# A change to a kernel

A Trainium2 kernel in Tile. Each change is traced through the code before it is run; then its result is given, and at the end why.

## The inputs

From the reference program:

~~~python
D_MODEL = 1024
BATCH = 1
SEQ = 256
DEPTH = 1
GRID_W = 64
N_Q_HEADS = 16
N_KV_HEADS = 4
HEAD_DIM = 64
ROPE_THETA = 10000.0
Q_BLOCK = 128
SSD_EXPAND = 2
D_INNER = SSD_EXPAND * D_MODEL
SSD_HEAD_DIM = 64
N_SSD_HEADS = D_INNER // SSD_HEAD_DIM
N_SSD_GROUPS = 4
D_STATE = 128
D_CONV = 5
CHUNK = 128
D_FF = 4 * D_MODEL
EPS = 1e-6
ATTN_Q_DIM = N_Q_HEADS * HEAD_DIM
ATTN_KV_DIM = N_KV_HEADS * HEAD_DIM
CONV_DIM = D_INNER + 2 * N_SSD_GROUPS * D_STATE
D_IN_PROJ = ATTN_Q_DIM + 2 * ATTN_KV_DIM + CONV_DIM + D_INNER + 2 * N_SSD_HEADS + 2 * D_MODEL
CHUNK_2 = 64
QBLK = 128
MIX_WIDTH = D_MODEL
DIFF_QK_DIM = 64
DIFF_V_DIM = 2 * DIFF_QK_DIM
DIFF_HEADS = (MIX_WIDTH // 2) // DIFF_V_DIM
SB_DIM = 64
SB_HEADS = (MIX_WIDTH // 2) // SB_DIM
NUM_BUCKETS = 32
MAX_DISTANCE = 128
D_FF_2 = ((8 * D_MODEL + 3 * 256 - 1) // (3 * 256)) * 256
DIFF_Q_COLS = DIFF_HEADS * 2 * DIFF_QK_DIM
DIFF_V_COLS = DIFF_HEADS * DIFF_V_DIM
SB_COLS = SB_HEADS * SB_DIM
def setup_inputs(seed=0):
    out = dict(first_inputs(seed))
    for name, value in second_inputs(seed + 1).items():
        if name != "x":
            out[name + "_2"] = value
    return out
def setup_inputs(seed=0):
    import zlib
    import numpy as np
    out = dict(_drawn_inputs(seed))
    spreads = {}
    factors = {'norm1_w': 8.0,
     'norm2_w': 5.201,
     'q_norm_w': 8.0,
     'k_norm_w': 8.0,
     'conv_b': 22.338,
     'ssd_D': 200.0,
     'ssd_norm_w': 25.11,
     'q_norm_w_2': 3.34,
     'k_norm_w_2': 3.428,
     'lambda_q1_2': 8.0,
     'lambda_k1_2': 6.873,
     'lambda_q2_2': 200.0,
     'diff_out_norm_w_2': 24.036,
     'lambda_k2_2': 64.0,
     'sb_out_norm_w_2': 26.501,
     'norm2_w_2': 8.0}
    for name, (base, spread) in spreads.items():
        noise = np.random.default_rng([zlib.crc32(name.encode()), seed]).standard_normal(out[name].shape)
        drawn = base * np.exp(spread * noise) if base else spread * noise
        out[name] = __import__('jax').numpy.asarray(drawn.astype(out[name].dtype))
    for name, factor in factors.items():
        out[name] = (out[name] * factor).astype(out[name].dtype)
    return out
~~~

## The kernel

This version passes the check below. Parts that the changes do not touch are left out, as marked.

~~~python
import math
from contextlib import ExitStack
import concourse.bass as bass
import concourse.tile as tile
from concourse import mybir
from concourse._compat import with_exitstack
F32 = mybir.dt.float32
FR = mybir.dt.float32r
AF = mybir.ActivationFunctionType
ALU = mybir.AluOpType
AX = mybir.AxisListType
PSUM = bass.MemoryType.PSUM
DRAM = bass.MemoryType.DRAM
P = 128
T = 256
D = 1024
KD = D // P
EPS = 1e-6
NEG = -(2.0 ** 100)
SUB = 1024
FFT = 32
FF2T = 22
GRID_C = 12288.0
LAMBDA_INIT = 0.8 - 0.6 * math.exp(-0.3 * 0)
MANUAL = None
AHEAD, FAR = 2, 5
ADA_ATT, ADA_SSD = range(2, 8), range(0, 16, 2)
STARTM = {mybir.EngineType.PE, mybir.EngineType.Activation}
WARM = (6, 8)
MODI = (0, 1, 2, 7)
VEC = {}
_n = 0
for _name, _w in (("n1", 8), ("n2", 8), ("bada", 48), ("convw", 120), ("convb", 24), ("dtb", 1), ("alog", 1),
                  ("dskip", 16), ("ssdn", 16), ("n1b", 8), ("n2b", 8), ("qn2", 1), ("kn2", 1), ("don", 1), ("son", 1)):
    VEC[_name] = (_n, _n + _w)
    _n += _w
NVEC = _n
ROW = {}
_n = 0
for _name, _w in (("wq", 64), ("wqs", 64), ("wk", 64), ("wks", 64), ("lam", 256)):
    ROW[_name] = (_n, _n + _w)
    _n += _w
NROW = _n
CON = {}
NCON = {}
for _g, _l in (("A", (("cos", 128), ("sin", 128))),
               ("B", (("mF", 128), ("mB", 128), ("cLT", 768), ("cR", 8))),
               ("D", (("ntri", 128), ("mS", 128), ("oneh", 512)))):
    _n = 0
    for _name, _w in _l:
        CON[_name] = (_g, _n, _n + _w)
        _n += _w
    NCON[_g] = _n
def stream_widths():
    w = [256, 768, 960] + [1024, 960] * (KD - 1)
    cols = {
        "xs": 9 * KD * P, "z": 16 * KD * P, "vkq": 3 * KD * 512, "ga": 8 * KD * P, "ao": 8 * KD * P,
        "gs": 8 * KD * P, "so": 8 * 16 * P, "wo": 8 * KD * P, "m1": FFT * KD * P, "m2": 8 * FFT * P,
        "in2": 24 * KD * P, "out2": 8 * KD * P, "gu": 2 * FF2T * KD * P, "dn": 8 * FF2T * P,
    }
    for c in cols.values():
        while c > 0:
            w.append(min(SUB, c))
            c -= w[-1]
    return w
WIDTHS = stream_widths()
NSTREAM = P * sum(WIDTHS)
class Stream:
    def __init__(self, nc, flat, pools, ahead=AHEAD, far=0):
        self.nc, self.flat = nc, flat
        self.stage_p, self.h_p, self.l_p = pools
        self.subs = []
        off = 0
        for w in WIDTHS:
            self.subs.append((off, w))
            off += P * w
        self.stage, self.ready = {}, {}
        self.nload = self.nsplit = 0
        self.cur, self.pos = -1, 0
        self.ahead, self.far = ahead, far
    def load(self, upto):
        while self.nload < min(len(self.subs), upto):
            i = self.nload
            off, n = self.subs[i]
            t = self.stage_p.tile([P, SUB], F32, tag="wst", name=f"wst{i}")
            self.nc.sync.dma_start(t[:, 0:n], self.flat[off:off + P * n].rearrange("(p c) -> p c", p=P))
            self.stage[i] = t
            self.nload += 1
    def split(self, upto):
        nc = self.nc
        while self.nsplit < min(len(self.subs), upto):
            i = self.nsplit
            self.load(i + 1)
            n = self.subs[i][1]
            t = self.stage.pop(i)
            wh = self.h_p.tile([P, SUB], FR, tag="wh", name=f"wh{i}")
            wl = self.l_p.tile([P, SUB], FR, tag="wl", name=f"wl{i}")
            nc.scalar.activation(wh[:, 0:n], t[:, 0:n], AF.Copy)
            nc.vector.tensor_tensor(wl[:, 0:n], t[:, 0:n], wh[:, 0:n].bitcast(F32), ALU.subtract)
            self.ready[i] = (wh, wl)
            self.nsplit += 1
    def next(self, cols):
        if self.cur < 0 or self.pos >= self.subs[self.cur][1]:
            self.ready.pop(self.cur, None)
            self.cur += 1
            self.pos = 0
            self.split(self.cur + 1 + self.ahead)
            self.load(self.cur + 1 + self.far)
        wh, wl = self.ready[self.cur]
        a = self.pos
        self.pos += cols
        assert self.pos <= self.subs[self.cur][1]
        return wh[:, a:a + cols], wl[:, a:a + cols]
class Gemm:
    def __init__(self, env, acts, m, evac, per=2, width=T):
        self.env, self.acts, self.m, self.evac, self.per, self.width = env, acts, m, evac, per, width
        self.i, self.ps, self.pend = 0, None, None
    def step(self):
        i, K, w = self.i, len(self.acts), self.width
        if i % self.per == 0:
            self.ps = self.env["bank"]()
        a = (i % self.per) * w
        for k in range(K):
            self.env["mm3"](self.ps[:, a:a + w], self.env["st"].next(P), self.acts[k], k == 0, k == K - 1)
        self.i += 1
        self.flush()
        if self.i % self.per == 0 or self.i == self.m:
            self.pend = (self.evac, i // self.per, self.ps)
        return self.i < self.m
    def flush(self):
        if self.pend is not None:
            f, j, ps = self.pend
            self.pend = None
            f(j, ps)
    def run(self, n=None, between=None):
        n = self.m - self.i if n is None else n
        for _ in range(n):
            self.step()
            if between is not None:
                between()
        if self.i == self.m:
            self.flush()
@with_exitstack
def build(ctx: ExitStack, tc: tile.TileContext, A, out, tap=None, upto=99):
    nc = tc.nc
    V, S, G, PE = nc.vector, nc.scalar, nc.gpsimd, nc.tensor
    if MANUAL:
        ctx.enter_context(tc.manual_schedule(engines=MANUAL))
    def taps(name, ap):
        if tap is not None and name in tap:
            nc.sync.dma_start(tap[name], ap)
    cp = ctx.enter_context(tc.tile_pool(name="cp", bufs=1))
    dr = ctx.enter_context(tc.tile_pool(name="dr", bufs=1, space=DRAM))
    stp = ctx.enter_context(tc.tile_pool(name="stp", bufs=5))
    whp = ctx.enter_context(tc.tile_pool(name="whp", bufs=4))
    wlp = ctx.enter_context(tc.tile_pool(name="wlp", bufs=4))
    fmp = ctx.enter_context(tc.tile_pool(name="fmp", bufs=44))
    wkp = ctx.enter_context(tc.tile_pool(name="wkp", bufs=8))
    wep = ctx.enter_context(tc.tile_pool(name="wep", bufs=2))
    smp = ctx.enter_context(tc.tile_pool(name="smp", bufs=12))
    psg = ctx.enter_context(tc.tile_pool(name="psg", bufs=2, space=PSUM))
    psm = ctx.enter_context(tc.tile_pool(name="psm", bufs=6, space=PSUM))
    uid = [0]
    def nm(p):
        uid[0] += 1
        return f"{p}{uid[0]}"
    def fm(dt=FR):
        return fmp.tile([P, 2, T], dt, tag="fm", name=nm("fm"))
    def wk():
        return wkp.tile([P, 512], F32, tag="wk", name=nm("wk"))
    def we():
        return wep.tile([P, 512], F32, tag="we", name=nm("we"))
    def sm(n=16):
        return smp.tile([P, 32], F32, tag="sm", name=nm("sm"))[:, 0:n]
    def gbank():
        return psg.tile([P, 512], F32, tag="g", name=nm("g"))
    def mbank():
        return psm.tile([P, 512], F32, tag="m", name=nm("m"))
    anyb = [0]
    def abank():
        anyb[0] += 1
        return gbank() if anyb[0] % 4 == 0 else mbank()
    def fl(t):
        return t.rearrange("p a t -> p (a t)")
    def b3(ap2, n, m):
        return ap2.unsqueeze(2).to_broadcast([P, n, m])
    def bc(ap, n):
        return ap.unsqueeze(1).to_broadcast([ap.shape[0], n, ap.shape[1]])
    st = Stream(nc, A["ws"], (stp, whp, wlp))
    def mm3(ps, x, y, first, last, **kw):
        (xh, xl), (yh, yl) = x, y
        PE.matmul(ps, xh, yh, start=first, stop=False, **kw)
        PE.matmul(ps, xh, yl, start=False, stop=False, **kw)
        PE.matmul(ps, xl, yh, start=False, stop=last, **kw)
    env_g = {"bank": gbank, "mm3": mm3, "st": st}
    env_a = {"bank": abank, "mm3": mm3, "st": st}
    def pairs(h, l, n):
        return [(h[k // 2][:, k % 2, :], l[k // 2][:, k % 2, :]) for k in range(n)]
    def split2(h_, l_, src):
        S.activation(h_, src, AF.Copy)
        V.tensor_tensor(l_, src, h_.bitcast(F32), ALU.subtract)
    def pin(ins):
        tc.keep_in_program_order(ins)
    def acts_set(name):
        pin(S.preload_act_table_set(name))
    crow = stp.tile([P, SUB], F32, tag="wst", name="crow")[0:1, :]
    nc.sync.dma_start(crow, A["c"])
    st0_c = ExitStack()
    st0 = st0_c.enter_context(tc.tile_pool(name="st0", bufs=7))
    xt_ = []
    for t in range(2):
        xt_.append(st0.tile([P, D], F32, tag="ada", name=f"xt{t}"))
        nc.sync.dma_start(xt_[t], A["x"][t])
    vec = cp.tile([P, NVEC], F32, name="vec")
    def vc(name, i=0, n=1):
        a = VEC[name][0]
        return vec[:, a + i:a + i + n]
    ones = cp.tile([P, P], F32, name="ones")
    V.memset(ones, 1.0)
    half = cp.tile([P, 32], F32, name="half")
    V.memset(half, -0.5)
    rt0 = cp.tile([P, 4], F32, name="rt0")
    ident = cp.tile([P, P], F32, name="ident")
    G.affine_select(ident, ones, pattern=[[1, P]], compare_op=ALU.is_equal, fill=0.0, base=0, channel_multiplier=-1)
    acts_set("silu_and_others")
    row = cp.tile([P, NROW], F32, name="row")
    con = {"A": cp.tile([P, NCON["A"]], F32, name="conA")}
    def rw(name):
        a, b = ROW[name]
        return row[:, a:b]
    def cn(name):
        g, a, b = CON[name]
        return con[g][:, a:b]
    modv = cp.tile([P, 48], F32, name="modv")
    cs = cp.tile([P, D], F32, name="cs")
    adat = {}
    def ada_load(m, pool=stp):
        adat[m] = pool.tile([P, D], F32, tag="wst" if pool is stp else "ada", name=f"ada{m}")
        nc.sync.dma_start(adat[m], A["ada"][m])
    def ada_go(m):
        t = adat.pop(m)
        V.scalar_tensor_tensor(t, t, 1.0, cs, ALU.mult, ALU.mult, accum_out=modv[:, m:m + 1])
    class Rstd:
        def __init__(self, n):
            self.n, self.acc, self.first = n, cp.tile([P, 512], F32, tag="acc", name=nm("acc")), True
        def add(self, x):
            if self.first:
                S.activation(self.acc, x, AF.Square)
            else:
                sq = we()
                S.activation(sq, x, AF.Square)
                G.tensor_tensor(self.acc, self.acc, sq, ALU.add)
            self.first = False
        def tokens(self, parts=None):
            pss = [mbank(), mbank()]
            parts = [self.acc] if parts is None else parts
            r = cp.tile([P, 2], F32, tag="rtok", bufs=2, name=nm("rtok"))
            for j, acc in enumerate(parts):
                for t in range(2):
                    for i in range(2):
                        PE.matmul(pss[t][:, 0:1], acc[:, i * T + t * P:i * T + (t + 1) * P], ones[:, 0:1],
                                  start=j == 0 and i == 0, stop=j == len(parts) - 1 and i == 1)
            for t in range(2):
                V.tensor_scalar(r[:, t:t + 1], pss[t][:, 0:1], 1.0 / self.n, EPS, ALU.mult, ALU.add)
            G.tensor_tensor(r, r, half[:, 0:2], ALU.pow)
            return r
        def finish(self, parts=None, r=None):
            r = self.tokens(parts) if r is None else r
            d = wk()[:, 0:T]
            ps = mbank()[:, 0:T]
            for t in range(2):
                V.tensor_scalar(d[:, t * P:(t + 1) * P], ident, r[:, t:t + 1], None, ALU.mult)
                PE.matmul(ps[:, t * P:(t + 1) * P], ones, d[:, t * P:(t + 1) * P], start=True, stop=True)
            o = cp.tile([P, T], F32, tag="rstd", bufs=2, name=nm("rstd"))
            S.activation(o, ps, AF.Copy)
            return o
    ada_load(0, st0)
    st.load(1)
    ada_load(1, st0)
    nc.sync.dma_start(vec, A["vec"])
    st.load(3)
    ada_load(2, st0)
    ada_load(3, st0)
    st.load(5)
    with tc.manual_schedule(engines=STARTM) if STARTM else ExitStack():
        warm = gbank()
        def warmup(n):
            for _ in range(n):
                PE.matmul(warm[:, 0:P], ones, ones, start=True, stop=True)
        warmup(WARM[0])
        psc = [mbank(), mbank()]
        for i in range(2):
            PE.matmul(psc[i], ones[0:1, :], crow[:, i * 512:(i + 1) * 512], start=True, stop=True)
        warmup(WARM[1])
        junk = [wk() for _ in range(4)]
        rt = cp.tile([P, 2], F32, name="rt")
        for i in range(2):
            S.activation(junk[i], xt_[0][:, i * 512:(i + 1) * 512], AF.Square, accum_out=rt0[:, i:i + 1])
        S.activation(cs[:, 0:512], psc[0], AF.Silu)
        S.activation(junk[2], xt_[1][:, 0:512], AF.Square, accum_out=rt0[:, 2:3])
        V.scalar_tensor_tensor(junk[3], xt_[1][:, 512:D], 1.0, xt_[1][:, 512:D], ALU.mult, ALU.mult, accum_out=rt0[:, 3:4])
        S.activation(cs[:, 512:D], psc[1], AF.Silu)
        V.tensor_tensor(rt, rt0[:, 0::2], rt0[:, 1::2], ALU.add)
        V.tensor_scalar(rt, rt, 1.0 / D, EPS, ALU.mult, ALU.add)
        G.tensor_tensor(rt, rt, half[:, 0:2], ALU.pow)
        ada_go(0)
        dg = wk()[:, 0:T]
        for t in range(2):
            V.tensor_scalar(dg[:, t * P:(t + 1) * P], ident, rt[:, t:t + 1], None, ALU.mult)
        st.split(1)
        ada_go(1)
        xr = [fm(F32) for _ in range(4)]
        pst = [mbank() for _ in range(4)]
        def turn(k):
            for i in range(2):
                for t in range(2):
                    c = 2 * k + i
                    PE.matmul(pst[k][:, i * T + t * P:i * T + (t + 1) * P], xt_[t][:, c * P:(c + 1) * P], dg[:, t * P:(t + 1) * P],
                              start=True, stop=True)
            S.activation(fl(xr[k]), pst[k], AF.Copy)
        shc = cp.tile([P, 8], F32, name="shc")
        g1c = cp.tile([P, 8], F32, name="g1c")
        b1s = cp.tile([P, 8], F32, name="b1s")
        G.tensor_scalar(b1s, vc("bada", 8, 8), 1.0, None, ALU.add)
        hh = [fm() for _ in range(4)]
        hl = [fm() for _ in range(4)]
        hk = pairs(hh, hl, 8)
        def modulate(k):
            sh, g_ = shc[:, k:k + 1], g1c[:, k:k + 1]
            G.tensor_scalar(sh, modv[:, 2 * k:2 * k + 1], vc("bada", k), None, ALU.add)
            G.tensor_scalar(g_, modv[:, 2 * k + 1:2 * k + 2], b1s[:, k:k + 1], vc("n1", k), ALU.add, ALU.mult)
            t = we()[:, 0:T]
            x_ = xr[k // 2][:, k % 2, :]
            S.activation(hk[k][0], x_, AF.Identity, bias=sh, scale=g_)
            S.activation(t, x_, AF.Identity, bias=sh, scale=g_)
            return lambda: V.tensor_tensor(hk[k][1], t, hk[k][0].bitcast(F32), ALU.subtract)
        turn(0)
        lo = modulate(0)
        st.split(2)
        lo()
        st.split(3)
        banks = [gbank() for _ in range(2)] + [mbank() for _ in range(6)]
        for k in range(KD):
            if k + 2 < KD:
                ada_load(2 * k + 4, st0)
                ada_load(2 * k + 5, st0)
                st.load(2 * k + 7)
            else:
                st.far = FAR
            for i in range(16):
                n = P if i < 15 else 64
                o = banks[i // 2][0:n, (i % 2) * T:(i % 2 + 1) * T]
                mm3(o, st.next(n), hk[k], k == 0 and i % 2 == 0, k == KD - 1, skip_group_check=True)
                if k == 0 and i in (1, 3, 5):
                    turn((i + 1) // 2)
                if k + 1 < KD and i == MODI[0]:
                    ada_go(2 * k + 2)
                if k + 1 < KD and i == MODI[1]:
                    ada_go(2 * k + 3)
                if k + 1 < KD and i == MODI[2]:
                    lo = modulate(k + 1)
                if k + 1 < KD and i == MODI[3]:
                    lo()
            if k == 3:
                nc.sync.dma_start(con["A"], A["conA"])
                nc.sync.dma_start(row, A["row"])
    st0_c.close()
    phB = ExitStack()
    bp = phB.enter_context(tc.tile_pool(name="phB", bufs=1))
    bp2 = phB.enter_context(tc.tile_pool(name="phB2", bufs=2))
    con["B"] = bp.tile([P, NCON["B"]], F32, name="conB")
    nc.sync.dma_start(con["B"], A["conB"])
    adan = [16, 16]
    def ada_step():
        if adan[0] < 48:
            ada_load(adan[0])
            adan[0] += 1
        if adan[1] < adan[0] - 1 or adan[0] == 48 and adan[1] < 48:
            ada_go(adan[1])
            adan[1] += 1
    def ada_upto(n):
        while adan[1] < n:
            ada_step()
    BC = [fm(F32) for _ in range(4)]
    XS = [fm(F32) for _ in range(8)]
    Z = [fm(F32) for _ in range(8)]
    def dest(m):
        return BC[m // 2][:, m % 2, :] if m < 8 else XS[(m - 8) // 2][:, (m - 8) % 2, :]
    def conv(m):
        ch = m + 16 if m < 8 else m - 8
        raw = dest(m)
        w = lambda i: vc("convw", 5 * ch + i)
        acc = wk()[:, 0:T]
        S.activation(acc, raw, AF.Copy, scale=w(2))
        for i in (0, 1, 3, 4):
            s = i - 2
            a, b = max(0, -s), T - max(0, s)
            V.scalar_tensor_tensor(acc[:, a:b], raw[:, a + s:b + s], w(i), acc[:, a:b], ALU.mult, ALU.add)
        return lambda: S.activation(raw, acc, AF.Silu, bias=vc("convb", ch))
    def evac_raw(ps, m, n):
        t = BC[m // 2] if m < 8 else XS[(m - 8) // 2]
        if n == 2:
            S.activation(fl(t), ps, AF.Copy)
        else:
            S.activation(t[:, m % 2, :], ps[:, 0:T], AF.Copy)
    todo, last = list(range(15)) + list(range(16, 24)) + [15], [None]
    def conv_step():
        f = last[0]
        last[0] = conv(todo.pop(0)) if todo else None
        if f:
            f()
    for b in range(8):
        evac_raw(banks[b], 2 * b, 2 if b < 7 else 1)
    dtv = cp.tile([64, T], F32, name="dtv")
    S.activation(dtv, banks[7][0:64, T:2 * T], AF.Identity, bias=vec[0:64, VEC["dtb"][0]:VEC["dtb"][1]])
    Gemm(env_g, hk, 9, lambda j, ps: evac_raw(ps, 16 + 2 * j if j < 4 else 15, 2 if j < 4 else 1)).run(between=conv_step)
    Gemm(env_g, hk, 16, lambda j, ps: S.activation(fl(Z[j]), ps, AF.Silu)).run(between=conv_step)
    while last[0]:
        conv_step()
# ... lines 420 to 426 left out
    H, F_, B_ = slice(0, 64), slice(0, 32), slice(32, 64)
    dA = [dr.tile([2, 32, 2, 384], FR, name=f"dA{q}") for q in range(2)]
    dL = [dr.tile([2, 2, 32, T], FR, name=f"dL{q}") for q in range(2)]
    def half2():
        t = fm(F32)
        return t[H, 0, :], t[H, 1, :]
    def decays():
# ... lines 434 to 465 left out
        for q in range(2):
            cum = fl(fm(F32))[H, 0:258].rearrange("p (c t) -> p c t", c=2)
            V.memset(cum[:, :, 0:1], 0.0)
            for c in range(2):
                V.tensor_tensor_scan(cum[:, c, 1:129], ones[H, :], a2[q][:, c * P:(c + 1) * P], 0.0, ALU.mult, ALU.add)
            l3 = lr[q].rearrange("p (c t) -> p c t", c=2)
            V.tensor_scalar(l3[F_], cum[F_, :, 1:129], 1.0, None, ALU.mult)
# ... lines 473 to 481 left out
            yield
            hi, lo, l2 = fl(fm())[H, 0:384], fl(fm())[H, 0:384], fm()
            split2(hi, lo, al_)
            for k, t in ((0, hi), (1, lo)):
                nc.gpsimd.dma_start(dA[q].rearrange("d h k c -> k (d h) c")[k], t)
            split2(l2[H, 0, :], l2[H, 1, :], lr[q])
# ... lines 488 to 494 left out
    mFr = bp.tile([P, 2, P], FR, name="mFr")
    idr = bp.tile([P, P], FR, name="idr")
    S.activation(idr, ident, AF.Copy)
    S.activation(mFr[:, 0, :], cn("mF"), AF.Copy)
    S.activation(mFr[:, 1, :], cn("mB"), AF.Copy)
    Rt = [bp.tile([P, 4, T], FR, name=f"R{i}") for i in range(2)]
    for i in range(2):
        V.tensor_copy(Rt[i], cn("cR")[:, 4 * i:4 * i + 4].unsqueeze(2).to_broadcast([P, 4, T]))
    LT = {}
    def load_R(g, half):
        for q in range(2):
            r0 = 32 if q == 0 else 96
            nc.gpsimd.dma_start(Rt[half][r0:r0 + 4], dL[q][:, :, 8 * g + 4 * half:8 * g + 4 * half + 4, :].rearrange("d k h c -> (d k) h c"))
    def load_LT(g):
        lt = bp2.tile([P, 2, 384], FR, tag="LT", name=f"LT{g}")
        S.activation(lt.rearrange("p d c -> p (d c)"), cn("cLT"), AF.Copy)
        for q in range(2):
            r0 = 64 * q
            nc.gpsimd.dma_start(lt[r0:r0 + 16], dA[q][:, 8 * g:8 * g + 8].rearrange("d h k c -> (h k) d c"))
        LT[g] = lt
    tabs = {}
    for q, sc in (("q", 0.125), ("k", 1.0)):
        c_, s_ = cp.tile([P, 2, 64], F32, name=f"c{q}"), cp.tile([P, 2, 64], F32, name=f"s{q}")
        V.scalar_tensor_tensor(c_, cn("cos").rearrange("p (t d) -> p t d", t=2), sc, bc(rw("w" + q), 2), ALU.mult, ALU.mult)
        V.scalar_tensor_tensor(s_, cn("sin").rearrange("p (t d) -> p t d", t=2), sc, bc(rw("w" + q + "s"), 2), ALU.mult, ALU.mult)
        tabs[q] = (c_, s_)
    def gemm_tm(pss, k0=0, k1=KD):
        for k in range(k0, k1):
            w = st.next(512)
            for t in range(2):
                mm3(pss[t], (hk[k][0][:, t * P:(t + 1) * P], hk[k][1][:, t * P:(t + 1) * P]), w, k == 0, k == KD - 1)
    def head_rstd(pss, nh, d, post=None, r=None):
        ss = sm(2 * nh)
# ... lines 528 to 556 left out
    rq = [cp.tile([P, 16], F32, name=f"rq{i}") for i in range(2)]
# ... lines 558 to 571 left out
    def q_stats(pss, half):
        head_rstd(pss, 8, 64, r=rq[half])
    def q_trans(pss, half):
        o = [rope(pss[t], 8, t, "q") for t in range(2)]
        def go():
            for i in range(2):
                qps = gbank()
                for t in range(2):
                    for a in range(2):
                        c = 2 * i + a
                        PE.transpose(qps[:, a * T + t * P:a * T + (t + 1) * P], o[t][:, c * P:(c + 1) * P], ident)
                S.activation(fl(qT[2 * half + i]), qps, AF.Copy)
        return go
# ... lines 585 to 590 left out
    for t in range(2):
        for g in range(2):
            PE.transpose(kps[:, g * T + t * P:g * T + (t + 1) * P], ko[t][:, g * P:(g + 1) * P], ident)
    S.activation(fl(kT), kps, AF.Copy)
    q_stats(ps0, 0)
# ... lines 596 to 598 left out
    GA = [fm(F32) for _ in range(4)]
# ... lines 600 to 607 left out
    def at_scores(pi):
        gp = pi // 4
        pss = [mbank(), mbank()]
        for t in range(2):
            for par in range(2):
                o = 64 * par
                PE.matmul(pss[par][:, t * T:(t + 1) * T], qT[pi // 2][o:o + 64, pi % 2, t * P:(t + 1) * P], kT[o:o + 64, gp, :],
                          start=True, stop=True)
        res = []
        for par in range(2):
# ... lines 618 to 620 left out
            nmx = sm(2)
            V.tensor_reduce(nmx, ps.rearrange("p (a k) -> p a k", a=2), AX.X, ALU.max, negate=True)
            V.tensor_tensor(nmx, nmx, r2, ALU.mult)
            p_ = wk()
# ... lines 625 to 630 left out
    def at_diag(res):
        d_ = wk()
        for par in range(2):
            rs = sm(2)
            V.reciprocal(rs, res[par][1])
            for t in range(2):
                V.tensor_scalar(d_[:, (2 * par + t) * P:(2 * par + t + 1) * P], ident, rs[:, t:t + 1], None, ALU.mult)
        return d_
    def at_turn(res, d_):
        PT = []
        for par in range(2):
            pp = mbank()
            for t in range(2):
                for kt in range(2):
                    PE.matmul(pp[:, kt * T + t * P:kt * T + (t + 1) * P], res[par][0][:, t * T + kt * P:t * T + (kt + 1) * P],
                              d_[:, (2 * par + t) * P:(2 * par + t + 1) * P], start=True, stop=True)
            w = wk()
            if par == 0:
# ... lines 649 to 653 left out
    def at_values(pi, PT):
        po = mbank()[:, 0:T]
        for kt in range(2):
            for par in range(2):
                g = 2 * (pi // 4) + par
                PE.matmul(po[64 * par:64 * par + 64, :], Vt[:, kt, g * 64:(g + 1) * 64], PT[par][:, kt * T:(kt + 1) * T],
                          start=kt == 0, stop=kt == 1, skip_group_check=True)
        split2(ah[pi // 2][:, pi % 2, :], al[pi // 2][:, pi % 2, :], po)
    sc = {0: at_scores(0)}
# ... lines 663 to 683 left out
    CB = []
    for g in range(4):
        ps = mbank()
        for s_ in range(2):
            PE.matmul(ps[:, s_ * T:(s_ + 1) * T], BC[g // 2][:, g % 2, s_ * P:(s_ + 1) * P], BC[2 + g // 2][:, g % 2, :],
                      start=True, stop=True)
        t = fm(F32)
        S.activation(fl(t), ps, AF.Copy)
# ... lines 692 to 698 left out
    GS = [fm(F32) for _ in range(4)]
# ... lines 700 to 703 left out
    def ssd_decay(j):
# ... lines 705 to 707 left out
        def ex(o, d, a, lc, mask):
            PE.matmul(o, lt[:, d, a:a + P], R[:, hs, lc * P:(lc + 1) * P], start=True, stop=not mask)
            if mask:
                PE.matmul(o, idr, mFr[:, d, :].unsqueeze(1).to_broadcast([P, 2, P]), start=False, stop=True)
        pa, pb, pc = mbank(), mbank(), mbank()
        pa3 = pa.rearrange("p (h l) -> p h l", h=2)
        pb3 = pb.rearrange("p (h l) -> p h l", h=2)
        pc4 = pc.rearrange("p (h x l) -> p h x l", h=2, x=2)
        ex(pa3[:, :, 0:P], 0, 0, 0, True)
        ex(pa3[:, :, P:T], 0, T, 1, False)
        ex(pc4[:, :, 0, :], 1, 0, 0, True)
        ex(pc4[:, :, 1, :], 0, P, 1, True)
        ex(pb3[:, :, P:T], 1, P, 1, True)
        ex(pb3[:, :, 0:P], 1, T, 0, False)
        M = bp2.tile([P, 2, 2, T], F32, tag="M", name=f"M{j}")
# ... lines 723 to 728 left out
        for s_ in range(2):
            PE.transpose(pt[:, s_ * P:(s_ + 1) * P], xs[:, s_ * P:(s_ + 1) * P], ident)
        xt = wk()[:, 0:T]
        S.activation(xt, pt, AF.Copy)
# ... lines 733 to 736 left out
    def ssd_out(j, M, xt):
        py = mbank()[:, 0:T]
        for s_ in range(2):
            for q in range(2):
                PE.matmul(py[64 * q:64 * q + 64, :], xt[:, s_ * P + 64 * q:s_ * P + 64 * q + 64], M[:, q, s_, :],
                          start=s_ == 0, stop=s_ == 1, skip_group_check=True)
        def post():
            xs = XS[j // 2][:, j % 2, :]
            if j % 2 == 0:
                ypair.append(wk())
            y = ypair[-1][:, (j % 2) * T:(j % 2 + 1) * T]
            V.scalar_tensor_tensor(y, xs, vc("dskip", j), py, ALU.mult, ALU.add)
            V.tensor_tensor(y, y, Z[j // 2][:, j % 2, :], ALU.mult)
            h_, l_ = yh[j // 2][:, j % 2, :], yl[j // 2][:, j % 2, :]
            S.activation(h_, y, AF.Copy, scale=vc("ssdn", j))
            V.scalar_tensor_tensor(l_, y, vc("ssdn", j), h_.bitcast(F32), ALU.mult, ALU.subtract)
            if j % 2 == 1:
                rs_ssd.add(ypair[-1])
        return post
    cur, post = ssd_decay(0), None
    for j in range(16):
        if j % 4 == 1 and j < 12:
            load_LT(j // 4 + 1)
        if j % 2 == 1 and j // 2 + 2 < 8:
            n = j // 2 + 2
            load_R(n // 2, n % 2)
# ... lines 763 to 775 left out
    def ev_so(j, ps):
        t = we()
        V.tensor_tensor(t, ps, fl(GS[j]), ALU.mult)
        V.tensor_tensor(t, t, fl(GA[j]), ALU.add)
        split2(fl(mh[j]), fl(ml[j]), t)
# ... lines 781 to 790 left out
    md = cp.tile([P, 4, 8], F32, name="md")
    phC = ExitStack()
    cp3 = phC.enter_context(tc.tile_pool(name="phC", bufs=1))
    xgh = cp3.tile([P, 8, T + 2], FR, name="xgh")
    xgl = cp3.tile([P, 8, T + 2], FR, name="xgl")
# ... lines 796 to 805 left out
    for k in range(4):
        nc.sync.dma_start(x1[k], A["xT"][:, 2 * k:2 * k + 2, :])
    xk = [x1[k // 2][:, k % 2, :] for k in range(8)]
    def ev_wo(j, ps):
        for i in range(2):
            m = 2 * j + i
            V.scalar_tensor_tensor(xk[m], ps[:, i * T:(i + 1) * T], gate1[:, m:m + 1], xk[m], ALU.mult, ALU.add)
            S.activation(xgh[:, m, 0:T], xk[m], AF.Copy, scale=g2[:, m:m + 1])
            V.scalar_tensor_tensor(xgl[:, m, 0:T], xk[m], g2[:, m:m + 1], xgh[:, m, 0:T].bitcast(F32), ALU.mult, ALU.subtract)
        rs2.add(fl(x1[j]))
# ... lines 816 to 821 left out
    def ev_m1(m, ps):
        w = we()
        t, v = w[:, 0:T], w[:, T:2 * T]
        b = sm(1)
        V.tensor_copy(b, ps[:, T:T + 1])
        V.tensor_tensor(t, ps[:, 0:T], r2[0], ALU.mult)
        S.activation(t, t, AF.Relu, bias=b)
        S.activation(v, t, AF.Square)
        split2(fh[m // 2][:, m % 2, :], fl_[m // 2][:, m % 2, :], v)
# ... lines 831 to 840 left out
    def ev_m2(j, ps):
        for i in range(2):
            m = 2 * j + i
            V.scalar_tensor_tensor(xk[m], ps[:, i * T:(i + 1) * T], md[:, 3, m:m + 1], xk[m], ALU.mult, ALU.add)
            h_, l_ = uh[j][:, i, :], ul[j][:, i, :]
            S.activation(h_, xk[m], AF.Copy, scale=vc("n1b", m))
            V.scalar_tensor_tensor(l_, xk[m], vc("n1b", m), h_.bitcast(F32), ALU.mult, ALU.subtract)
        rsu.add(fl(x1[j]))
# ... lines 849 to 855 left out
    dp = phD.enter_context(tc.tile_pool(name="phD", bufs=1))
    dp2 = phD.enter_context(tc.tile_pool(name="phD2", bufs=2))
    con["D"] = dp.tile([P, NCON["D"]], F32, name="conD")
    nc.sync.dma_start(con["D"], A["conD"])
    relb = dp.tile([32, 4], F32, name="relb")
    nc.sync.dma_start(relb, A["relb"])
    psq = [mbank(), mbank()]
    gemm_tm(psq, 0, 2)
# ... lines 864 to 866 left out
    bias = dp.tile([P, 4, 384], F32, name="bias")
    dB = dr.tile([4, P, 512], F32, name="dB")
    ps = gbank()
    PE.matmul(ps[0:4, :], relb, cn("oneh")[0:32, :], start=True, stop=True)
    w = wk()[0:4, :]
    S.activation(w, ps[0:4, :], AF.Copy)
    nc.sync.dma_start(dB, w.unsqueeze(1).to_broadcast([4, P, 512]))
    for h in range(4):
        skew = dB[h].rearrange("p c -> (p c)")[P - 1:P - 1 + P * 511].rearrange("(p c) -> p c", c=511)[:, 0:T]
        nc.sync.dma_start(bias[:, h, P:384], skew)
        nc.sync.dma_start(bias[:, h, 0:P], skew[:, P:T])
    V.memset(bias[0:64, :, 64:128], NEG)
    V.memset(bias[0:64, :, 320:384], NEG)
    gemm_tm(psq, 5, 8)
    rT2 = cp.tile([P, 2], F32, name="rT2")
# ... lines 882 to 889 left out
    lam = cp.tile([P, 1], F32, name="lam")
    V.scalar_tensor_tensor(lam, lt_[:, 0:1], LAMBDA_INIT, lt_[:, 1:2], ALU.add, ALU.subtract)
    donw = cp.tile([P, 1], F32, name="donw")
# ... lines 893 to 899 left out
    def dnorm(pss, sc):
        r = head_rstd(pss, 8, 64, rT2)
        us = []
        for t in range(2):
            V.tensor_scalar(r[:, 8 * t:8 * t + 8], r[:, 8 * t:8 * t + 8], rT[:, t:t + 1], sc, ALU.mult, ALU.mult)
            u = wk()
            V.tensor_tensor(u.rearrange("p (h d) -> p h d", d=64), pss[t].rearrange("p (h d) -> p h d", d=64),
                            b3(r[:, 8 * t:8 * t + 8], 8, 64), ALU.mult)
            us.append(u)
        return us
    def dtrans(us, dst, wn):
        for i in range(2):
            tp = mbank()
            for t in range(2):
                for a in range(2):
                    h = 2 * i + a
                    PE.transpose(tp[:, a * T + t * P:a * T + (t + 1) * P], us[t][:, h * P:(h + 1) * P], ident)
            S.activation(fl(dst[i]), tp, AF.Copy, scale=vc(wn))
    uq = dnorm(psq, 0.125)
# ... lines 919 to 928 left out
    AT = {}
    def d_scores(h):
        w = dp2.tile([P, 2, 384], F32, tag="dl", name=f"dl{h}")
        pss = [mbank()[:, 0:384] for _ in range(2)]
        for a, b, n0 in ((0, P, P), (P, 384, T)):
            for c in range(2):
                o = 64 * c
                q_, k_ = dqT[h // 2][o:o + 64, h % 2, :], dkT[h // 2][o:o + 64, h % 2, :]
                q0 = 0 if a == 0 else P
                PE.matmul(pss[c][:, a:b], q_[:, q0:q0 + P], k_[:, 0:n0], start=True, stop=True)
        for c in range(2):
            V.tensor_tensor(w[:, c, :], pss[c], bias[:, h, :], ALU.add)
        sss = []
        for a, b in ((0, P), (P, 384)):
            nmx = sm(2)
            V.tensor_reduce(nmx, w[:, :, a:b], AX.X, ALU.max, negate=True)
            ss = sm(2)
            for c in range(2):
# ... lines 947 to 949 left out
    def d_mix(w, sss):
        for (a, b), ss in zip(((0, P), (P, 384)), sss):
            V.reciprocal(ss, ss)
            V.tensor_scalar(ss[:, 1:2], ss[:, 1:2], lam, None, ALU.mult)
            V.tensor_scalar(w[:, 1, a:b], w[:, 1, a:b], ss[:, 1:2], None, ALU.mult)
            V.scalar_tensor_tensor(w[:, 0, a:b], w[:, 0, a:b], ss[:, 0:1], w[:, 1, a:b], ALU.mult, ALU.subtract)
    def d_turn(h, w):
        pt = mbank()[:, 0:384]
        for k0 in range(0, 384, P):
            PE.transpose(pt[:, k0:k0 + P], w[:, 0, k0:k0 + P], ident)
        at = dp2.tile([P, 384], F32, tag="at", name=f"at{h}", bufs=4)
        S.activation(at, pt, AF.Copy)
        AT[h] = at
# ... lines 963 to 971 left out
    nones = dp.tile([P, P], F32, name="nones")
    V.memset(nones, -1.0)
    mSr = dp.tile([P, P], FR, name="mSr")
    S.activation(mSr, mS, AF.Copy)
    idr2 = dp.tile([P, P], FR, name="idr2")
    S.activation(idr2, ident, AF.Copy)
    dv = [fl(fm(F32)) for _ in range(2)]
    sv = [fl(fm(F32)) for _ in range(2)]
    def s_log(h):
        o = 64 * (h % 2)
        q_, k_ = sqT[h // 4][o:o + 64, (h // 2) % 2, :], skT[h // 4][o:o + 64, (h // 2) % 2, :]
        z = mbank()[:, 0:384]
        PE.matmul(z[:, 0:T], k_[:, 0:P], q_, start=True, stop=True)
        PE.matmul(z[:, T:384], k_[:, P:T], q_[:, P:T], start=False, stop=True, skip_group_check=True)
        e = wk()[:, 0:384]
        S.activation(e, z, AF.Abs)
        S.activation(e, e, AF.Exp, scale=-1.0)
        S.activation(e, e, AF.Ln, bias=1.0)
# ... lines 990 to 994 left out
    def s_exp(h, z, e):
        kw = dict(start=False, skip_group_check=True)
        PE.matmul(z[:, 0:P], idr2, mSr, stop=False, **kw)
        PE.matmul(z[:, T:384], idr2, mSr, stop=False, **kw)
        PE.matmul(z[:, 0:T], ntri, e[:, 0:T], stop=False, **kw)
        PE.matmul(z[:, P:T], nones, e[:, T:384], stop=True, **kw)
        PE.matmul(z[:, T:384], ntri, e[:, T:384], stop=True, **kw)
        a = fl(fm(F32))[:, 0:384]
        S.activation(a, z, AF.Exp)
        return a
# ... lines 1005 to 1014 left out
        S.activation(dv[t], psd[t], AF.Copy, scale=rT[:, t:t + 1])
# ... lines 1016 to 1021 left out
        S.activation(sv[t], psd[t], AF.Copy, scale=rT[:, t:t + 1])
    xh = [fm() for _ in range(4)]
    xl = [fm() for _ in range(4)]
    def out_norm(pss, nh, d):
        r = head_rstd(pss, nh, d)
        us = []
        for t in range(2):
            u = wk()
            V.tensor_tensor(u.rearrange("p (h d) -> p h d", d=d), pss[t].rearrange("p (h d) -> p h d", d=d),
                            b3(r[:, t * nh:(t + 1) * nh], nh, d), ALU.mult)
            us.append(u)
        return us
    def mix_out(us, k0, wcol):
        for i in range(2):
            tp = mbank()
            for a in range(2):
                for t in range(2):
                    c = 2 * i + a
                    PE.transpose(tp[:, a * T + t * P:a * T + (t + 1) * P], us[t][:, c * P:(c + 1) * P], ident)
            k = (k0 + 2 * i) // 2
            S.activation(fl(xh[k]), tp, AF.Copy, scale=wcol)
            V.scalar_tensor_tensor(fl(xl[k]), tp, wcol, fl(xh[k]).bitcast(F32), ALU.mult, ALU.subtract)
# ... lines 1044 to 1055 left out
    for t in range(2):
        po = mbank()
        for h in range(8):
            o = po[:, h * 64:(h + 1) * 64]
            if t == 0:
                PE.matmul(o, SA[h][:, 0:P], sv[0][:, h * 64:(h + 1) * 64], start=True, stop=True)
            else:
                PE.matmul(o, SA[h][:, P:T], sv[0][:, h * 64:(h + 1) * 64], start=True, stop=False)
                PE.matmul(o, SA[h][:, T:384], sv[1][:, h * 64:(h + 1) * 64], start=False, stop=True)
        pos.append(po)
    mix_out(ud, 0, donw)
# ... lines 1067 to 1069 left out
    def out2(half, m):
        for k in range(4 * half, 4 * half + 4):
            mm3(banks[m // 2][:, (m % 2) * T:(m % 2 + 1) * T], st.next(P), xx[k], k == 0 and m % 2 == 0, k == 7, skip_group_check=True)
    for m in range(8):
        out2(0, m)
# ... lines 1075 to 1097 left out
    def ev_gu(j, ps):
        w = we()
        V.tensor_tensor(w.rearrange("p (a t) -> p a t", a=2), ps.rearrange("p (a t) -> p a t", a=2), bc(rg[0], 2), ALU.mult)
        S.activation(w[:, 0:T], w[:, 0:T], AF.Silu)
        V.tensor_tensor(w[:, 0:T], w[:, 0:T], w[:, T:2 * T], ALU.mult)
        split2(wh_[j // 2][:, j % 2, :], wl_[j // 2][:, j % 2, :], w[:, 0:T])
# ... lines 1104 to 1107 left out
    def ev_dn(j, ps):
        V.tensor_tensor(fl(x1[j]), ps, fl(x1[j]), ALU.add)
        nc.sync.dma_start(out[:, 2 * j:2 * j + 2, :], x1[j])
    Gemm(env_a, pairs(wh_, wl_, FF2T), 8, ev_dn).run()
def _fm_cols(np, w):
    K, M = w.shape
    return w.reshape(K // P, P, M // P, P).transpose(1, 2, 0, 3).reshape(P, -1)
def _tm_cols(np, w):
    K, M = w.shape
    return w.reshape(K // P, P, M // 512, 512).transpose(1, 2, 0, 3).reshape(P, -1)
def host_inputs(np, I):
    f = lambda n: np.asarray(I[n])
    w_in = f("w_in")[0]
    q, k, v, xs, B, C, z, dt, ga, gs = np.split(w_in, [1024, 1280, 1536, 3584, 4096, 4608, 6656, 6720, 7744], axis=1)
    heads = [(2 * gp + par) * 4 + i for gp in range(2) for i in range(4) for par in range(2)]
    qp = q.reshape(D, 16, 64)[:, heads].reshape(D, D)
    ao = f("w_attn_out")[0].reshape(16, 64, D)[heads].reshape(D, D)
    first = np.concatenate([B, C, xs[:, :896], dt], axis=1).reshape(KD, P, 1984).transpose(1, 0, 2).reshape(P, -1)
    w2 = f("w_in_2")[0]
    dq, dk, dv, sq, sk, sv = np.split(w2, 6, axis=1)
    o2 = f("w_out_2")[0].reshape(2, 4, P, 8, P).transpose(2, 0, 3, 1, 4).reshape(P, -1)
    gu = np.concatenate([f("w_gate_2")[0].reshape(KD, P, FF2T, 1, P), f("w_up_2")[0].reshape(KD, P, FF2T, 1, P)],
                        axis=3).transpose(1, 2, 3, 0, 4).reshape(P, -1)
    fmc, tmc = (lambda w: _fm_cols(np, w)), (lambda w: _tm_cols(np, w))
    parts = [first, fmc(xs[:, 1024:]), fmc(xs[:, 896:1024]), fmc(z), tmc(np.concatenate([v, k], axis=1)), tmc(qp), fmc(ga), fmc(ao), fmc(gs),
# ... lines 1133 to 1137 left out
    for w in WIDTHS:
        ws[o:o + P * w] = allc[:, a:a + w].ravel()
        o += P * w
        a += w
    assert a == allc.shape[1]
    wt = f("w_ada")[0].T.reshape(6, 8, P, D)
    order = [(s, m) for m in range(8) for s in (0, 1)] + [(s, m) for s in (2, 3, 4, 5) for m in range(8)]
    ada = np.stack([wt[s, m] for s, m in order])
    col = lambda a: np.asarray(a).reshape(-1, P).T
    vec = np.empty((P, NVEC), np.float32)
    def put(name, a):
        s, e = VEC[name]
        vec[:, s:e] = a
    put("n1", col(f("norm1_w")[0]))
    put("n2", col(f("norm2_w")[0]))
    put("bada", col(f("b_ada")[0]))
    put("convw", f("conv_w")[0].reshape(5, 24, P).transpose(2, 1, 0).reshape(P, 120))
    put("convb", col(f("conv_b")[0]))
    rep = lambda a: np.concatenate([a, a])[:, None]
    put("dtb", rep(f("dt_bias")[0].reshape(64)))
    put("alog", rep(f("A_log")[0].reshape(64)))
    put("dskip", col(np.repeat(f("ssd_D")[0], 64)))
    put("ssdn", col(f("ssd_norm_w")[0]))
    put("n1b", col(f("norm1_w_2")[0]))
    put("n2b", col(f("norm2_w_2")[0]))
    put("qn2", rep(f("q_norm_w_2")[0]))
    put("kn2", rep(f("k_norm_w_2")[0]))
    put("don", f("diff_out_norm_w_2")[0][:, None])
    put("son", rep(f("sb_out_norm_w_2")[0]))
    sw = np.arange(64).reshape(2, 2, 16)[:, ::-1].ravel()
    qn, kn = f("q_norm_w")[0], f("k_norm_w")[0]
    row1 = np.concatenate([qn, qn[sw], kn, kn[sw], f("lambda_q1_2")[0], f("lambda_k1_2")[0], f("lambda_q2_2")[0], f("lambda_k2_2")[0]])
    row = np.ascontiguousarray(np.broadcast_to(row1, (P, NROW)))
    return {
        "x": np.ascontiguousarray(f("x")[0].reshape(2, P, D)), "xT": np.ascontiguousarray(f("x")[0].T.reshape(KD, P, T).transpose(1, 0, 2)), "c": np.ascontiguousarray(f("c")[0]),
        "ws": ws, "ada": np.ascontiguousarray(ada), "vec": vec, "row": row, **host_consts(np), "relb": np.ascontiguousarray(f("rel_bias_2")),
    }
def host_consts(np):
    con = {g: np.zeros((P, n), np.float32) for g, n in NCON.items()}
    def put(name, a):
        g, s, e = CON[name]
        con[g][:a.shape[0], s:e] = a
    inv = (np.float32(10000.0) ** (-np.arange(0, 32, 2, dtype=np.float32) / np.float32(32))).astype(np.float32)
    pos = np.arange(T)
    ang = np.stack([(pos // 64).astype(np.float32)[:, None] * inv, (pos % 64).astype(np.float32)[:, None] * inv], axis=1)
    cos, sin = np.cos(ang, dtype=np.float32), np.sin(ang, dtype=np.float32)
    c = np.stack([cos, cos], axis=2).reshape(2, P, 64).transpose(1, 0, 2).reshape(P, 128)
    s = np.stack([-sin, sin], axis=2).reshape(2, P, 64).transpose(1, 0, 2).reshape(P, 128)
    put("cos", c)
    put("sin", s)
    r, cidx = np.arange(P)[:, None], np.arange(P)[None, :]
    put("mF", np.where(cidx >= r, 0.0, NEG))
    put("mB", np.where(cidx <= r, 0.0, NEG))
    put("ntri", np.where(r >= cidx, -1.0, 0.0))
    put("mS", np.where(r < cidx, 0.0, NEG))
    lt = np.zeros((P, 2, 384))
    cr = np.zeros((P, 8))
    for base in (32, 96):
        lt[base:base + 2, 0] = 1
        lt[base + 2:base + 4, 1] = 1
    for base in (0, 64):
        for h in range(8):
            cr[base + 2 * h:base + 2 * h + 2, h] = 1
    put("cLT", lt.reshape(P, 768))
    put("cR", cr)
    rel = np.arange(512) - 255
    n = np.abs(rel)
    nf = np.maximum(n, 1).astype(np.float32)
    large = 8 + (np.log(nf / np.float32(8)) / np.float32(math.log(128 / 8)) * np.float32(8)).astype(np.int32)
    bucket = (rel > 0) * 16 + np.where(n < 8, n, np.minimum(large, 15))
    put("oneh", (np.arange(32)[:, None] == bucket[None, :]).astype(np.float32))
    return {"con" + g: a for g, a in con.items()}
_INS = ["x", "xT", "c", "ws", "ada", "vec", "row", "conA", "conB", "conD", "relb"]
_OUTS = [((P, KD, T), "float32")]
def kernel(**inputs):
# ... lines 1213 to 1217 left out
    arrays, A = {}, {}
    for name in _INS:
        a = host[name]
        arrays[f"in_{name}_dram"] = a
        A[name] = nc.dram_tensor(f"in_{name}_dram", a.shape, mybir.dt.from_np(a.dtype), kind="ExternalInput").ap()
    out = nc.dram_tensor("out_0_dram", _OUTS[0][0], F32, kind="ExternalOutput").ap()
# ... lines 1224 to 1226 left out
    o = np.asarray(r.results[0]["out_0_dram"])
    return np.ascontiguousarray(o.transpose(1, 0, 2).reshape(D, T).T).reshape(1, T, D)
~~~

## The check

Each version is built for the chip and then run in the instruction-level simulator with its race detector on. The run must end, and the outputs must be finite and agree with the reference within bounds. A version can fail by a data race, a semaphore race, a deadlock, NaN or inf, wrong values, a read of memory that it has not written, or a refusal by the build. The simulator fills memory that was never written with NaN and refuses most reads of bytes that still belong to an earlier tile. Tile gives a tile its slot at its first write; tiles of one tag take their slots in the order in which the code first writes them, while other ready work may be reordered; a deadlock over slots is found when the kernel is built.

## Change 1, to the kernel above

~~~diff
--- before.py
+++ after.py
@@ -25,7 +25,7 @@
 MANUAL = None
 AHEAD, FAR = 2, 5
 ADA_ATT, ADA_SSD = range(2, 8), range(0, 16, 2)
-STARTM = {mybir.EngineType.PE, mybir.EngineType.Activation}
+STARTM = {mybir.EngineType.PE, mybir.EngineType.DVE, mybir.EngineType.Activation}
 WARM = (6, 8)
 MODI = (0, 1, 2, 7)
 VEC = {}
@@ -66,7 +66,7 @@
 WIDTHS = stream_widths()
 NSTREAM = P * sum(WIDTHS)
 class Stream:
-    def __init__(self, nc, flat, pools, ahead=AHEAD, far=0):
+    def __init__(self, nc, flat, pools, ahead=-1, far=0):
         self.nc, self.flat = nc, flat
         self.stage_p, self.h_p, self.l_p = pools
         self.subs = []
@@ -203,8 +203,8 @@
         tc.keep_in_program_order(ins)
     def acts_set(name):
         pin(S.preload_act_table_set(name))
-    crow = stp.tile([P, SUB], F32, tag="wst", name="crow")[0:1, :]
-    nc.sync.dma_start(crow, A["c"])
+    cc = cp.tile([P, KD], F32, name="cc")
+    nc.sync.dma_start(cc, A["c"])
     st0_c = ExitStack()
     st0 = st0_c.enter_context(tc.tile_pool(name="st0", bufs=7))
     xt_ = []
@@ -288,18 +288,22 @@
             for _ in range(n):
                 PE.matmul(warm[:, 0:P], ones, ones, start=True, stop=True)
         warmup(WARM[0])
+        S.activation(cc, cc, AF.Silu)
+        cd = stp.tile([P, SUB], F32, tag="wst", name="cd")
         psc = [mbank(), mbank()]
+        for k in range(KD):
+            V.tensor_scalar(cd[:, k * P:(k + 1) * P], ident, cc[:, k:k + 1], None, ALU.mult)
         for i in range(2):
-            PE.matmul(psc[i], ones[0:1, :], crow[:, i * 512:(i + 1) * 512], start=True, stop=True)
+            PE.matmul(psc[i], ones, cd[:, i * 512:(i + 1) * 512], start=True, stop=True)
         warmup(WARM[1])
         junk = [wk() for _ in range(4)]
         rt = cp.tile([P, 2], F32, name="rt")
         for i in range(2):
             S.activation(junk[i], xt_[0][:, i * 512:(i + 1) * 512], AF.Square, accum_out=rt0[:, i:i + 1])
-        S.activation(cs[:, 0:512], psc[0], AF.Silu)
+        S.activation(cs[:, 0:512], psc[0], AF.Copy)
         S.activation(junk[2], xt_[1][:, 0:512], AF.Square, accum_out=rt0[:, 2:3])
         V.scalar_tensor_tensor(junk[3], xt_[1][:, 512:D], 1.0, xt_[1][:, 512:D], ALU.mult, ALU.mult, accum_out=rt0[:, 3:4])
-        S.activation(cs[:, 512:D], psc[1], AF.Silu)
+        S.activation(cs[:, 512:D], psc[1], AF.Copy)
         V.tensor_tensor(rt, rt0[:, 0::2], rt0[:, 1::2], ALU.add)
         V.tensor_scalar(rt, rt, 1.0 / D, EPS, ALU.mult, ALU.add)
         G.tensor_tensor(rt, rt, half[:, 0:2], ALU.pow)
@@ -335,12 +339,15 @@
             S.activation(t, x_, AF.Identity, bias=sh, scale=g_)
             return lambda: V.tensor_tensor(hk[k][1], t, hk[k][0].bitcast(F32), ALU.subtract)
         turn(0)
-        lo = modulate(0)
-        st.split(2)
-        lo()
-        st.split(3)
         banks = [gbank() for _ in range(2)] + [mbank() for _ in range(6)]
         for k in range(KD):
+            if k > 0:
+                ada_go(2 * k)
+                ada_go(2 * k + 1)
+            lo = modulate(k)
+            st.split(2 * k + 2)
+            lo()
+            st.split(2 * k + 3)
             if k + 2 < KD:
                 ada_load(2 * k + 4, st0)
                 ada_load(2 * k + 5, st0)
@@ -348,22 +355,15 @@
             else:
                 st.far = FAR
             for i in range(16):
+                if k == 0 and i in (2, 4, 6):
+                    turn(i // 2)
+                if k == KD - 1 and i == 8:
+                    st.ahead = AHEAD
                 n = P if i < 15 else 64
                 o = banks[i // 2][0:n, (i % 2) * T:(i % 2 + 1) * T]
                 mm3(o, st.next(n), hk[k], k == 0 and i % 2 == 0, k == KD - 1, skip_group_check=True)
-                if k == 0 and i in (1, 3, 5):
-                    turn((i + 1) // 2)
-                if k + 1 < KD and i == MODI[0]:
-                    ada_go(2 * k + 2)
-                if k + 1 < KD and i == MODI[1]:
-                    ada_go(2 * k + 3)
-                if k + 1 < KD and i == MODI[2]:
-                    lo = modulate(k + 1)
-                if k + 1 < KD and i == MODI[3]:
-                    lo()
-            if k == 3:
-                nc.sync.dma_start(con["A"], A["conA"])
-                nc.sync.dma_start(row, A["row"])
+    nc.sync.dma_start(con["A"], A["conA"])
+    nc.sync.dma_start(row, A["row"])
     st0_c.close()
     phB = ExitStack()
     bp = phB.enter_context(tc.tile_pool(name="phB", bufs=1))
@@ -1169,7 +1169,7 @@
     row1 = np.concatenate([qn, qn[sw], kn, kn[sw], f("lambda_q1_2")[0], f("lambda_k1_2")[0], f("lambda_q2_2")[0], f("lambda_k2_2")[0]])
     row = np.ascontiguousarray(np.broadcast_to(row1, (P, NROW)))
     return {
-        "x": np.ascontiguousarray(f("x")[0].reshape(2, P, D)), "xT": np.ascontiguousarray(f("x")[0].T.reshape(KD, P, T).transpose(1, 0, 2)), "c": np.ascontiguousarray(f("c")[0]),
+        "x": np.ascontiguousarray(f("x")[0].reshape(2, P, D)), "xT": np.ascontiguousarray(f("x")[0].T.reshape(KD, P, T).transpose(1, 0, 2)), "c": np.ascontiguousarray(f("c")[0].reshape(KD, P).T),
         "ws": ws, "ada": np.ascontiguousarray(ada), "vec": vec, "row": row, **host_consts(np), "relb": np.ascontiguousarray(f("rel_bias_2")),
     }
 def host_consts(np):
~~~

### Trace

1. The hunks, in order.
- `STARTM` gains `DVE`: inside the start block the PE, DVE and Activation streams all keep program order.
- `Stream.__init__` default becomes `ahead=-1`: `next` calls `split(cur)` and not `split(cur + 3)`.
- `crow` (tag `wst`) is removed. `cc`, `[P, 8]` in `cp`, takes the DMA of `A["c"]`.
- Start block: Silu on `cc` in place, new tile `cd` (`stp`, tag `wst`), eight `V.tensor_scalar` writes into it, two matmuls from `ones` and `cd`, and the Silus into `cs` become Copies.
- The k loop: `ada_go`, `modulate`, `split(2k+2)`, `lo`, `split(2k+3)` move to its head.
- The i loop: turns move to i = 2, 4, 6, `st.ahead = AHEAD` is set at k = 7, i = 8, and the `conA` and `row` DMAs move after the loop.
- Host: `c` is reshaped to `(KD, P).T`.

2. Values of the new `c` path. Column k of `cc` holds c[128k + p] on partition p. `cd[:, k*P:(k+1)*P]` is `ident` times `cc[:, k:k+1]`, so it is a diagonal of silu(c) for block k. `ones` is [128, 128], so `ones.T @ cd` sums each column over partitions and puts silu(c[128k + j]) on every partition. Each `psc[i]` is 512 fp32, exactly one 2 KiB bank. The two Copies fill `cs[:, 0:512]` and `cs[:, 512:D]`. The value agrees with the earlier broadcast followed by Silu.

3. Legality and writers. `cc` is written by its DMA, then by the Silu, then read as a per-partition scalar. `ident` comes from `G.affine_select` before the block. `cd` has all 1024 columns written before its matmuls. All VectorE operands there are in SBUF. No unwritten read appears here.

4. Split indices with `ahead=-1`. Is `self.ready[self.cur]` always filled? Widths begin 256, 768, 960, then 1024, 960 pairs. k = 0 consumes subs 0, 1, 2, and `st.split(3)` precedes it. k = 1 consumes subs 3 and 4, and `st.split(5)` precedes it. k = 7 consumes 15 and 16, with `st.split(17)`. At k = 7, i = 8, `ahead` becomes 2 before `next` moves `cur` to 16, so `split(19)` runs and later GEMMs have their splits. The lookup is closed.

5. `wh` and `wl` slots, four each. k = 0 holds wh0 to wh2. At k = 1, wh3 takes the fourth and wh4 needs wh0, last read at k = 0, i = 1, earlier in the PE stream. At k = 7, i = 8, wh17 and wh18 need wh13 and wh14, read during k = 6. Nothing later is needed to free them.

6. PSUM tag `m`, six slots. First writes in code order: psc0, psc1, pst0, pst1 (before i = 2), pst2 (before i = 4), banks[2] (i = 4), pst3 (before i = 6), banks[3], and so on. The first six fill the pool. pst3 takes psc0, already copied to `cs`, and banks[3] takes psc1. banks[4] to banks[7] take pst0 to pst3, each freed by its `S.activation(fl(xr[k]), ...)`. For `g`, banks[0] takes the second slot and banks[1] takes `warm` after the warmups. All of these releases are earlier in code.

7. `st0`, seven slots: xt0, xt1, ada0 to ada3 make six, ada4 makes seven, and ada5 needs xt0. xt0's last readers are in `turn(3)` at k = 0, i = 6, which needs neither ada5 nor `wst5`. ada5 is first read in `ada_go(5)` at k = 2. That wait has a way out.

8. Tag `wst`, with `bufs=5`. Previously `crow` was first, then wst0 to wst4. The sixth tile, wst4, waited for `crow`, released by two early PE matmuls. Now `crow` is gone. Before the start block the code runs `st.load(1)`, `st.load(3)`, `st.load(5)`: wst0, then wst1 and wst2, then wst3 and wst4. Those are five DMA writes, and they take all five slots. `cd` is the sixth tile of the tag; its first write is `V.tensor_scalar(cd[:, k * P:(k + 1) * P], ...)` at k = 0. Tiles of one tag are first written in code order, so `cd` cannot pass wst4 and take a slot before it.

9. Who releases wst0? Its readers are in `split`: `nc.scalar.activation(wh[:, 0:n], t[:, 0:n], AF.Copy)` and `nc.vector.tensor_tensor(wl[:, 0:n], t[:, 0:n], ...)`. The first call is `st.split(1)`, after `ada_go(0)` and the `dg` writes, inside the same block. wst1 to wst4 are read later still. `MANUAL` is None, so could the scheduler bring `split(1)` forward? In this block `STARTM` names DVE and Activation, so both streams stay in program order. On DVE the `tensor_tensor` for wl0 stands behind the eight writes of `cd`. On Activation the Copy to wh0 stands behind `S.activation(cs[:, 0:512], psc[0], AF.Copy)`, which waits for the matmul reading `cd`.

10. The cycle: `cd`'s first write waits for release of a `wst` slot; the earliest release waits for wl0's DVE subtraction and wh0's copy; the subtraction waits behind `cd` on DVE, and the copy waits behind a consumer of `cd`. No other reader frees a slot: `ada_load` in this phase uses `st0`. The cycle depends on no timing.

11. Remaining places. `modulate(k)` for k > 0 has `ada_go(2k)` and `ada_go(2k + 1)` before it, and `lo()` follows its two Activation writes. `conA` and `row` load before `cn("cos")` and `rw` are used in `tabs`. The omitted lines of `host_inputs` and `kernel` do not bear on the `wst` count.

12. Weighing. The arithmetic, PSUM order and split indices close. The `wst` count does not: six live tiles over five slots, with every release behind the sixth tile's first write on ordered streams. It arises on every schedule and comes before any output, so the forecast is a slot deadlock, expected while the kernel is built.

Verdict before the run: it deadlocks (chance of passing: 3 in 100).

### Result

The version deadlocked.

~~~text
DeadlockException: Deadlock detected!
Tile cd_138 (needed by I-141, InstTensorScalarPtr from kernel.py::295) is waiting for a slot of tag 'wst' of pool 'stp' (bufs=5); all of that tag's slots are held by wst0_111, wst1_116, wst2_118, wst3_124, wst4_126.
Tile ada5_231 (needed by I-232, InstDMACopy from kernel.py::239) is waiting for a slot of tag 'ada' of pool 'st0' (bufs=7); all of that tag's slots are held by ada0_109, ada1_113, ada2_120, ada3_122, ada4_229, xt0_92, xt1_94.
If the tiles on a line above must be live at the same time, raise bufs= for their tag or give some of them another tag.
  line 1224, in kernel: with tile.TileContext(nc) as tc:
~~~

## Trying a fix

Steps 8 to 10 found this fault. `cd_138`, first written by I-141, is the sixth `wst` tile over `bufs=5`, held by wst0 to wst4. The `ada5_231` line is a wait behind it: ada0's release, by `ada_go(0)`, stands behind the writes of `cd` on DVE. `cd` needs slots outside `wst`; `wk` has spare ones.

~~~diff
--- before.py
+++ after.py
@@ -290,10 +290,10 @@
         warmup(WARM[0])
         S.activation(cc, cc, AF.Silu)
-        cd = stp.tile([P, SUB], F32, tag="wst", name="cd")
+        cd = [wk() for _ in range(2)]
         psc = [mbank(), mbank()]
         for k in range(KD):
-            V.tensor_scalar(cd[:, k * P:(k + 1) * P], ident, cc[:, k:k + 1], None, ALU.mult)
+            V.tensor_scalar(cd[k // 4][:, (k % 4) * P:(k % 4 + 1) * P], ident, cc[:, k:k + 1], None, ALU.mult)
         for i in range(2):
-            PE.matmul(psc[i], ones, cd[:, i * 512:(i + 1) * 512], start=True, stop=True)
+            PE.matmul(psc[i], ones, cd[i], start=True, stop=True)
         warmup(WARM[1])
         junk = [wk() for _ in range(4)]
~~~

The two `cd` tiles, four `junk` tiles and `dg` make seven of the eight `wk` slots, so none waits, and no SBUF is added. `wst` then holds only wst0 to wst4 until `split(1)` frees the first. ada5 can take ada0's slot after `ada_go(0)`, and the later split and PSUM orders close. The remaining risk is a fault in the moved k loop or in a left-out line, which the deadlock hid. Chance of passing: 90 in 100.

The patched version passed the check.

The pass bears out that `cd`'s place in the full `wst` tag made the fault. It was in the simulator, not on a chip. The patch cures the fault and keeps the whole change, taking two `wk` slots for `cd`.

## Why change 1 failed

Tiles of one tag take slots in the order of their first writes, and a full tag gives the next tile nothing until a holder's last use has run. The printed check gives the order, and the message shows `cd` waiting on five holders. Before the change the first `wst` tile was `crow`: it had its slot ahead of the loads, and only wst4 waited for it, behind two early matmuls that needed no further `wst` slot.

On a chip. The build stops while the instructions are being ordered, so no program exists and nothing reaches a chip.

The trace in hindsight. The forecast was right. Step 8 decided it by counting five `wst` loads before `cd`, and steps 9 and 10 closed the cycle on Activation and DVE. Step 7 is false in one point: it says that ada5 needs xt0, while any released slot of the tag serves, and ada0 is released earlier, by `ada_go(0)`, which here stood behind the writes of `cd` on DVE. Step 7 also judged ada5's wait on its own and found a way out. The message lists ada5 too, which fits a wait caught behind `cd`, so it is no second fault: the patched version leaves `st0` and its loads as they were, and it builds. The pass also bears out the PSUM order, the split indices and the value of the new `c` path in the simulator.

To carry over. When a tile moves or is added to a tag whose slots earlier tiles already fill, count those first writes in code order, then check that the first release is not behind the new tile's own writer or consumer, whether by a data dependency or on an engine kept in program order.
